# A change to a kernel

A Trainium2 kernel in raw Bass. Each change is traced through the code before it is run; then its result is given, and at the end why.

## The inputs

From the reference program:

~~~python
D_MODEL = 1024
BATCH = 1
SEQ = 512
DEPTH = 2
DEC_BATCH = 8
DEC_SEQ = 1
PAST_LEN = 256
PAGE_SIZE = 128
GROUP_W = D_MODEL // 4
HEAD_DIM = 64
N_HEADS_A = GROUP_W // HEAD_DIM
N_KV_HEADS = N_HEADS_A
N_IDX_HEADS = 8
IDX_DIM = 32
TOPK_MAX = 256
Q_BLOCK = 128
ROPE_THETA = 500000.0
B_W = GROUP_W
B_CONV = 3
C_W = GROUP_W
C_CONV = 31
D_HEAD_DIM = 64
D_HEADS = GROUP_W // D_HEAD_DIM
D_W = D_HEADS * D_HEAD_DIM
D_GROUPS = 2
D_STATE = 128
D_CONV = 4
D_XBC = D_W + 2 * D_GROUPS * D_STATE
SSD_CHUNK = 128
A_W = N_HEADS_A * HEAD_DIM
KV_W = N_KV_HEADS * HEAD_DIM
MIX_W = A_W + B_W + C_W + D_W
IN_SIZES = (A_W, KV_W, KV_W, N_IDX_HEADS * IDX_DIM, IDX_DIM, N_IDX_HEADS, B_W, B_W, B_W, 2 * C_W, D_W, D_XBC, D_HEADS)
IN_W = sum(IN_SIZES)
D_FF = -(-8 * D_MODEL // (3 * 256)) * 256
RMS_EPS = 1e-6
LN_EPS = 1e-5
kernel_name = 'hybrid_dsa_conv_ssd_decoder_step'
~~~

The reference program's inputs, by name, type and shape:

~~~text
x_prompt: float32 [1, 512, 1024]
x_sample: float32 [8, 1, 1024]
cache_k: float32 [2, 20, 128, 4, 64]
cache_v: float32 [2, 20, 128, 4, 64]
cache_kidx: float32 [2, 20, 128, 32]
page_table: int32 [8, 2]
state_bconv: float32 [2, 8, 2, 256]
state_cconv: float32 [2, 8, 30, 256]
state_dconv: float32 [2, 8, 3, 768]
state_ssm: float32 [2, 8, 4, 64, 128]
w_in: float32 [2, 1024, 3372]
w_out: float32 [2, 1024, 1024]
g_pre_mix: float32 [2, 1024]
g_post_mix: float32 [2, 1024]
g_pre_ffn: float32 [2, 1024]
g_post_ffn: float32 [2, 1024]
bconv_w: float32 [2, 3, 256]
cconv_w: float32 [2, 31, 256]
cconv_b: float32 [2, 256]
cln_g: float32 [2, 256]
cln_b: float32 [2, 256]
dconv_w: float32 [2, 4, 768]
dconv_b: float32 [2, 768]
dt_bias: float32 [2, 4]
a_log: float32 [2, 4]
d_skip: float32 [2, 4]
d_norm: float32 [2, 256]
ffn_gate: float32 [2, 1024, 2816]
ffn_up: float32 [2, 1024, 2816]
ffn_down: float32 [2, 2816, 1024]
~~~

## The kernel

This version passes the check below. Parts that the changes do not touch are left out, as marked.

~~~python
from contextlib import ExitStack
import numpy as np
import concourse.bass as bass
from concourse import mybir
F32 = mybir.dt.float32
F32R = mybir.dt.float32r
I32 = mybir.dt.int32
ALU = mybir.AluOpType
ACT = mybir.ActivationFunctionType
AX = mybir.AxisListType
P = 128
D_MODEL, SEQ, DEPTH, NS, PAST, PAGE = 1024, 512, 2, 8, 256, 128
HEADS, HD, IH, ID = 4, 64, 8, 32
TOPK_PROMPT, TOPK_SAMPLE = 128, 64
THETA = 500000.0
B_CONV, C_CONV, D_CONV = 3, 31, 4
D_FF = 2816
N_STATE = 128
W = 256
T = SEQ + NS
HALF = T // 2
KC = D_MODEL // P
FFC = D_FF // P
# ... lines 24 to 32 left out
ROWS_A = [("g_pre_mix", 8), ("g_post_mix", 8), ("g_pre_ffn", 8), ("g_post_ffn", 8), ("bconv_w", 6),
          ("cconv_w", 62), ("cconv_b", 2), ("cln_g", 2), ("cln_b", 2), ("d_norm", 2)]
ROWS_B = [("dconv_w", 24), ("dconv_b", 6)]
AT = {}
for _rows, _base in ((ROWS_A, 0), (ROWS_B, sum(n for _, n in ROWS_A))):
    for _name, _n in _rows:
        AT[_name] = _base
        _base += _n
NA_ROWS, NB_ROWS = sum(n for _, n in ROWS_A), sum(n for _, n in ROWS_B)
CONST = {}
# ... lines 43 to 75 left out
    a, _ = CONST["eps"]
    c[:, a], c[:, a + 1] = RMS_EPS, LN_EPS
    return c
def hybrid_decoder(nc, d, out):
# ... lines 80 to 90 left out
    def sem(name):
        sems.append(ctx.enter_context(nc.semaphore(name)))
        return sems[-1]
    with ctx:
# ... lines 95 to 99 left out
        all_par = sb("all_par", [P, DEPTH, NA_ROWS + NB_ROWS])
        par = sb("par", [P, 1, NA_ROWS + NB_ROWS])
        small = sb("small", [P, 64])
        pages = sb("pages", [1, 2 * NS], I32)
# ... lines 104 to 106 left out
        ctx_b = sb("ctx_b", [P, 2, NS, B_CONV])
        ctx_c = sb("ctx_c", [P, 2, NS, C_CONV])
        ctx_d = sb("ctx_d", [P, 6, NS, D_CONV])
# ... lines 110 to 116 left out
        u_hi, u_lo = over("u_hi", "u", 0, [P, KC, T]), over("u_lo", "side", 0, [P, KC, T])
        hid_hi, hid_lo = over("hid_hi", "hid", 0, [P, FFC, T]), over("hid_lo", "arena", 0, [P, FFC, T])
        y_lo = [over(f"y_lo{k}", *(("hid", (12 + k) * T) if k < 6 else ("ya", (k - 6) * T)), [P, 1, T]) for k in range(KC)]
# ... lines 120 to 125 left out
        PS = ctx.enter_context(nc.psum_tensor("PS", [P, 8, 512], F32))
        def view(t, at, *dims):
            n = int(np.prod(dims))
            v = t[:, at:at + n]
            names = "abcd"[:len(dims)]
            if len(dims) == 1:
                return v
            return v.rearrange(f"p ({' '.join(names)}) -> p {' '.join(names)}",
                               **{k: m for k, m in zip(names[:-1], dims[:-1])})
# ... lines 135 to 137 left out
        def pcol(name, i):
            return par[:, 0, AT[name] + i:AT[name] + i + 1]
        ident, ones = const("ident"), const("ones")
        feat = view(hid, 0, 18, T)
        BX, GB, GC, GA, GG, ZG, XBC = 0, 2, 4, 6, 8, 10, 12
# ... lines 143 to 155 left out
        squares = view(arena, 3744, KC, T)
        rows_of = [[view(arena, 4096 + (2 * l + q) * P, P) for q in range(2)] for l in range(DEPTH)]
        rows_cc, rows_cb, rows_cd = view(arena, 8160, 2, W), view(arena, 8672, W), view(arena, 8928, 3 * W)
        h_t = view(arena, 2048, HEADS, HD)
        read_c = view(arena, 0, HEADS, SEQ)
        decay = view(arena, 3744, 4 * QT, P)
        ecs = view(arena, 5792, HEADS, SEQ)
        xb_tok = view(arena, 7840, QT, 2 * W)
        xw = view(arena, 9888, QT, W)
        scaled = view(arena, 0, KC, T)
# ... lines 166 to 171 stand in the diff
        dt_rows = view(side, 3120, 2, HEADS, HD)[0:NS]
        temp = view(side, 4096, 4, T)
        ki_cache = view(side, 6176, 2 * NS, ID)
        prod_i = view(side, 6688, 512)
# ... lines 176 to 191 left out
        pool_tmp = [arena[:, 10928:11440], sb("pool_tmp", [P, SEQ])[:, :]]
# ... lines 193 to 205 left out
        def pair(i):
            return PS[:, 2 * i:2 * i + 2, 0:HALF]
        def bank(i):
            return PS[:, i, :]
        def halves(ap):
            return ap.rearrange("p (h n) -> p h n", h=2)
        def row(t, l):
            return t[bass.ds(l, 1)]
        const_in, rows_in, sample_in = sem("const_in"), sem("rows_in"), sem("sample_in")
        params_in, params_turned = sem("params_in"), sem("params_turned")
# ... lines 216 to 229 stand in the diff
                        for name, n in rows:
                            src = d[name][l:l + 1]
                            src = src.rearrange("o (c p) -> (o c) p", p=P) if src.ndim == 2 else \
# ... lines 233 to 268 stand in the diff
        tails_stored, ssm_in = sem("tails_stored"), sem("ssm_in")
# ... lines 270 to 277 left out
        m_scaled_ready, m_hi_ready, m_lo_ready = sem("m_scaled_ready"), sem("m_hi_ready"), sem("m_lo_ready")
# ... lines 279 to 285 stand in the diff
        feat_summed, feat_ready = sem("feat_summed"), sem("feat_ready")
        dec_pe, dec_dve, dec_max, dec_exp, dec_out = (sem("dec_pe"), sem("dec_dve"), sem("dec_max"), sem("dec_exp"),
# ... lines 288 to 293 left out
        vec, pool_step, conv_c_done, conv_c_started = sem("vec"), sem("pool_step"), sem("conv_c_done"), sem("conv_c_started")
        conv_d_done, conv_d_act, segments, dec_rows = (sem("conv_d_done"), sem("conv_d_act"), sem("segments"),
# ... lines 296 to 300 left out
        decd_pe, decd_dve, decd_act = sem("decd_pe"), sem("decd_dve"), sem("decd_act")
        glu_act, gate_in, tails_turned, tails_ready = (sem("glu_act"), sem("gate_in"), sem("tails_turned"),
                                                       sem("tails_ready"))
        ssm_done = sem("ssm_done")
        cln_pe, cln_act, cln_dve = sem("cln_pe"), sem("cln_act"), sem("cln_dve")
        dn_pe, dn_act, dn_dve = sem("dn_pe"), sem("dn_act"), sem("dn_dve")
        b_done = sem("b_done")
        out_summed, out_ready = sem("out_summed"), sem("out_ready")
        raw_in = [sem(f"raw_in{i}") for i in range(4)]
        part_hi, part_lo = sem("part_hi"), sem("part_lo")
        u_scaled, u_hi_ready, u_lo_ready = sem("u_scaled"), sem("u_hi_ready"), sem("u_lo_ready")
        gate_summed, up_summed, gate_ready = sem("gate_summed"), sem("up_summed"), sem("gate_ready")
        hidden_made, hidden_hi, hidden_lo = sem("hidden_made"), sem("hidden_hi"), sem("hidden_lo")
        y_hi_ready, y_lo_ready = sem("y_hi_ready"), sem("y_lo_ready")
        down_part, down_ready = sem("down_part"), sem("down_ready")
# ... lines 316 to 318 left out
        GU0 = KC
        DN0 = GU0 + 2 * FFC
        DOWN_PARTS = [(0, 6), (6, 6), (12, 5), (17, 5)]
        feat_tiles = []
        for s in FEAT_SLABS:
            for c in range(2):
                feat_tiles.append((s, c))
# ... lines 326 to 331 stand in the diff
            with nc.Block() as block:
                @block.sync
                def _(sp):
                    l = layer
                    def slab(n, w):
                        if n >= 2:
                            sp.wait_ge(slab_lo, n - 1)
                        sp.dma_start(slab_raw[n % 2][:, :, 0:w], cols("w_in", n * W, w)).then_inc(slab_in[n % 2], 16)
# ... lines 340 to 378 left out
                    def gate_up(j, col):
                        src = row(d["ffn_up" if j % 2 else "ffn_gate"], l)\
                            .rearrange("o (k p) n -> p (o k) n", p=P)[:, :, bass.ds(col, P)]
                        sp.dma_start(raw[j], src).then_inc(raw_in[j], 16)
                    with sp.Fori(0, FFC // 2) as i:
                        for j in range(4):
                            sp.wait_ge(part_lo, i * 4 + (GU0 + j - 3))
                            gate_up(j, i * (2 * P) + (j // 2) * P)
                    def down(q, col):
                        k, n = DOWN_PARTS[q]
                        src = row(d["ffn_down"], l).rearrange("o (k p) n -> p (o k) n", p=P)[:, k:k + n, bass.ds(col, P)]
                        sp.dma_start(raw[q][:, 0:n, :], src).then_inc(raw_in[q], 16)
                    with sp.Fori(0, KC) as m:
                        for q in range(4):
                            sp.wait_ge(part_lo, m * 4 + (DN0 + q - 3))
# ... lines 394 to 417 stand in the diff
                        if s == 2:
                            pe.wait_ge(root_ready, 1)
                            pe.wait_ge(states_in, 64)
                            per = 4 * (C_CONV - 1)
# ... lines 422 to 437 left out
                        for t in range(QT + 1):
                            m = P if t < QT else NS
                            to = bank(2 + g % 6)[0:m, 0:w]
# ... lines 441 to 592 left out
                    for c in range(QT):
                        to = bank(6 + c % 2)
# ... lines 595 to 600 left out
                    for c in range(QT):
# ... lines 602 to 614 left out
                        for h in range(HEADS):
                            r = HD * (h % 2)
                            to = bank(2 + h // 2)[r:r + HD, c * P:(c + 1) * P]
                            last = pe.matmul(to, xb_tok[:, c, h * HD:(h + 1) * HD], decay[:, h * QT + c, :],
                                             start=True, stop=(c == 0))
# ... lines 620 to 626 stand in the diff
                                for h in range(2):
                                    last = pe.matmul(pair(0)[:, h, :], ones, feat[:, GG + k, h * HALF:(h + 1) * HALF],
                                                     start=(k == 0), stop=(k == 1))
                            last.then_inc(cln_pe, 1)
                    pe.wait_ge(cln_act, 2)
                    for k in range(2):
                        for h in range(2):
                            last = pe.matmul(pair(0)[:, h, :], ones, temp[:, k, h * HALF:(h + 1) * HALF],
# ... lines 635 to 641 left out
                    for q in range(4):
                        last = pe.transpose(bank(4)[0:NS, q * P:(q + 1) * P], dc[:, 2 + q, SEQ:T], ident)
                    last.then_inc(decd_pe, 1)
                    pe.wait_ge(decd_dve, 1)
                    for b in range(NS):
                        if b >= 2:
# ... lines 648 to 697 stand in the diff
                        if s == 4:
# ... lines 699 to 701 left out
                        act.copy(tw_hi[s % 2][:, :, 0:w], slab_raw[s % 2][:, :, 0:w]).then_inc(slab_hi, 1)
                    slab_upper(0)
                    root_of(0, pair(0), 1.0 / D_MODEL, 0)
                    for k in range(KC):
                        act.wait_ge(m_scaled_ready, k + 1)
                        act.copy(u_hi[:, k, :], m_scaled[:, k, :]).then_inc(m_hi_ready, 1)
# ... lines 708 to 710 left out
                    for s in range(N_TOK):
                        w = W if s < 4 else ID + IH
                        for t in range(QT + 1):
                            act.wait_ge(tok_summed, g + 1)
                            if t < QT:
                                to = (tok_q, tok_k, tok_v, tok_qi, kiw)[s][:, t, :]
                            else:
                                to = tok8[:, s * W:s * W + w]
# ... lines 719 to 830 left out
                    for c in range(2):
                        act.activation(feat[:, GG + c, :], feat[:, GG + c, :], ACT.Silu, bias=pcol("cln_b", c))\
                           .then_inc(cln_act, 1)
                    act.wait_ge(tails_stored, layer * (16 * N_TAILS) + 16 * N_TAILS)
                    act.wait_ge(cln_act, 5)
                    y_upper(4, feat[:, GG:GG + 2, :])
                    act.wait_ge(dn_dve, 1)
                    for c in range(2):
                        act.activation(temp[:, 2 + c, :], feat[:, ZG + c, :], ACT.Square).then_inc(dn_act, 1)
                    act.wait_ge(dn_pe, 1)
                    act.activation(halves(root[:, :]), pair(1), ACT.Sqrt, bias=const("eps")[:, 0:1], scale=1.0 / W)\
                       .then_inc(dn_act, 1)
                    act.wait_ge(dn_dve, 3)
                    y_upper(6, feat[:, ZG:ZG + 2, :])
# ... lines 845 to 852 stand in the diff
                        act.activation(squares[:, k, :], x[:, k, :], ACT.Square).then_inc(squares_ready, 1)
                    root_of(2, pair(1), 1.0 / D_MODEL, 0)
                    for k in range(KC):
                        act.wait_ge(u_scaled, k + 1)
                        act.copy(u_hi[:, k, :], scaled[:, k, :]).then_inc(u_hi_ready, 1)
                    act.wait_ge(stored, layer * (16 * N_SSM) + 16 * N_SSM)
                    def hidden_tile(i, c, next_n):
                        for q, summed in ((0, gate_summed), (1, up_summed)):
                            part = GU0 + 2 * c + q + 2
                            upper(part, summed, i * 2 + (c + 1), i * 16 + 16 * (part // 4 + 1), next_n)
                            if q == 0:
                                act.activation(halves(hid_gate[:, c, :]), pair(2 * c), ACT.Silu).then_inc(gate_ready, 1)
                        act.wait_ge(hidden_made, i * 2 + (c + 1))
                        act.copy(hid_hi[:, bass.ds(i * 2 + c, 1), :], hid_f[:, c:c + 1, :]).then_inc(hidden_hi, 1)
# ... lines 867 to 872 left out
                    def down_tile(i, c, parts):
                        for q in parts:
                            part = DN0 + 4 * c + q + 2
# ... lines 876 to 878 left out
                        act.copy(u[:, bass.ds(i * 2 + c, 1), :].rearrange("p o (h n) -> p (o h) n", h=2), pair(c))\
                           .then_inc(down_ready, 1)
                        act.activation(ffn_squares[:, bass.ds(i * 2 + c, 1), :].rearrange("p o (h n) -> p (o h) n", h=2),
                                       pair(c), ACT.Square).then_inc(down_ready, 1)
                    with act.Fori(0, KC // 2 - 1) as i:
                        down_tile(i, 0, range(4))
                        down_tile(i, 1, range(4))
# ... lines 886 to 891 stand in the diff
                    def step(ins):
                        ins.then_inc(vec, 1)
                        made[0] += 1
                    def settle():
                        dve.wait_ge(vec, made[0])
                    def normalise(n, gain, to, made_sem, hi_sem, lo_sem, lower):
# ... lines 898 to 1073 left out
                    dve.tensor_scalar(self_p[0:32, :], const("sample_of_row")[0:32, :], p_row[0:32, 256:257], None, ALU.mult)\
                       .then_inc(dec_dve, 1)
# ... lines 1076 to 1081 stand in the diff
                        s = score[:, blk - 1, 0:keys]
                        dve.wait_ge(idx_rect, n + 1)
                        if h == 0:
                            dve.tensor_scalar(s, rect[:, n % 2, 0:keys], w, None, ALU.mult).then_inc(idx_added, 1)
                        else:
                            dve.wait_ge(idx_added, n)
                            dve.scalar_tensor_tensor(s, rect[:, n % 2, 0:keys], w, s, ALU.mult, ALU.add).then_inc(idx_added, 1)
                    dve.wait_ge(idx_added, len(IDX))
# ... lines 1090 to 1108 stand in the diff
                            dve.tensor_tensor(feat[:, GA + c, :], feat[:, GA + c, :], feat[:, GG + c, :], ALU.mult).then_inc(gate_in, 1)
                        dve.wait_ge(gate_in, 2)
                        for c in range(2):
                            step(dve.tensor_copy(ctx_c[:, c, :, C_CONV - 1], feat[:, GA + c, SEQ:T]))
                        settle()
# ... lines 1114 to 1120 stand in the diff
                            step(dve.max(chunk_best[:, blk - 1, :], score[:, blk - 1, 0:(blk + 1) * P]))
                        settle()
# ... lines 1123 to 1125 left out
                    settle()
                    for blk in range(1, QT):
# ... lines 1128 to 1153 stand in the diff
                    dve.wait_ge(gate_in, 4)
# ... lines 1155 to 1166 stand in the diff
                        w = pcol("cconv_w", 2 * (C_CONV - 1 - back))
                        acc = feat[:, GG, back:SEQ]
                        if back:
                            settle()
                            step(dve.scalar_tensor_tensor(acc, feat[:, GA, 0:SEQ - back], w, acc, ALU.mult, ALU.add))
                        else:
                            step(dve.tensor_scalar(acc, feat[:, GA, 0:SEQ], w, pcol("cconv_b", 0), ALU.mult, ALU.add))
# ... lines 1174 to 1199 left out
                    dve.sem_inc(conv_c_done, 1)
                    def lower(part, count, n=KC):
                        dve.wait_ge(part_hi, count)
                        dve.tensor_tensor(w_lo[part % 2][:, 0:n, :], raw[part % 4][:, 0:n, :],
                                          w_hi[part % 2][:, 0:n, :].bitcast(F32), ALU.subtract).then_inc(part_lo, 1)
                    def y_lower(k, source):
                        dve.wait_ge(y_hi_ready, k // 2 + 1)
                        for c in range(2):
                            dve.tensor_tensor(y_lo[k + c][:, 0, :], source[:, c, :], u_hi[:, k + c, :].bitcast(F32), ALU.subtract)\
# ... lines 1209 to 1214 stand in the diff
                    dve.wait_ge(dt_pe, 6)
# ... lines 1216 to 1224 left out
                    dve.sem_inc(dt_dve, 1)
# ... lines 1226 to 1236 left out
                    for c in range(QT):
                        dve.wait_ge(ssd_act, HEADS + 1 + c)
                        dve.tensor_tensor(xw[:, c, :].rearrange("p (h c) -> p h c", c=HD),
                                          xb_tok[:, c, 0:W].rearrange("p (h c) -> p h c", c=HD),
                                          we4[:, c, :].unsqueeze(2).broadcast_to([P, HEADS, HD]), ALU.mult).then_inc(ssd_dve, 1)
# ... lines 1242 to 1250 left out
                    settle()
# ... lines 1252 to 1258 stand in the diff
                                step(dve.scalar_tensor_tensor(f, pair(0), -1.0 / W, f, ALU.mult, ALU.add))
                            settle()
                            dve.sem_inc(cln_dve, 1)
# ... lines 1262 to 1265 left out
                        else:
                            end = ecs[:, :, (c + 1) * P - 1].unsqueeze(2).broadcast_to([P, HEADS, HD])
                            step(dve.tensor_tensor(h_t, h_t, end, ALU.mult))
                            settle()
                            dve.tensor_tensor(flat_h, flat_h, new, ALU.add).then_inc(state_dve, 1)
# ... lines 1271 to 1360 left out
                def _(pool):
# ... lines 1362 to 1381 left out
                    for t, name in ((bconv_sample, "state_bconv"), (cconv_sample, "state_cconv"), (dconv_sample, "state_dconv")):
# ... lines 1383 to 1409 stand in the diff
                                              (tail_d, 3, dconv_prompt, dconv_sample)):
# ... lines 1411 to 1414 left out
                    pool.dma_start(row(ssm_prompt, l)[0:1, 0].rearrange("o (c h) p n -> (h p) (o c) n", c=2), ssm_rows)\
# ... lines 1416 to 1421 stand in the diff
                    pool.wait_ge(stored, layer * (16 * N_SSM) + 16 * N_SSM)
# ... lines 1423 to 1427 left out
        with nc.Block() as block:
            @block.tensor
            def _(pe):
                for t in range(QT + 1):
                    m = P if t < QT else NS
                    for q in range(2):
                        n = 2 * t + q
                        if n >= 8:
                            pe.wait_ge(y_copied, n - 7)
                        for c in range(4):
                            last = pe.transpose(bank(n % 8)[0:m, c * P:(c + 1) * P], x[:, 4 * q + c, t * P:t * P + m], ident)
                        last.then_inc(y_turned, 1)
            @block.vector
            def _(dve):
                for t in range(QT + 1):
                    m = P if t < QT else NS
                    for q in range(2):
                        dve.wait_ge(y_turned, 2 * t + q + 1)
                        dve.tensor_copy(y_rows[0:m, t, 512 * q:512 * (q + 1)], bank((2 * t + q) % 8)[0:m, :]).then_inc(y_copied, 1)
            @block.sync
            def _(sp):
                for t in range(QT + 1):
                    sp.wait_ge(y_copied, 2 * t + 2)
                    to = y_prompt[0, t * P:(t + 1) * P, :] if t < QT else y_sample.rearrange("b s f -> (b s) f")
                    sp.dma_start(to, y_rows[0:P if t < QT else NS, t, :]).then_inc(y_stored, 16)
                sp.wait_ge(y_stored, 16 * (QT + 1))
# ... lines 1454 to 1478 left out
~~~

## The check

Each version is built for the chip and then run in the instruction-level simulator with its race detector on. The run must end, and the outputs must be finite and agree with the reference within bounds. A version can fail by a data race, a semaphore race, a deadlock, NaN or inf, wrong values, a read of memory that it has not written, or a refusal by the build. The simulator fills memory that was never written with NaN and refuses most reads of bytes that still belong to an earlier tile. The race detector takes semaphore waits and drains, with what follows from them, as order. Queue order serves between TensorE's matmuls and transposes, except in the row-tile case below; on another engine it does not order a compute instruction's write after an earlier compute instruction's read, whatever the distance. It also counts as data races, when nothing orders them, two engines on one PSUM bank and 32-partition quadrant, reads included; two matmuls from different row tiles of one tiling mode into one bank and quadrant; and two Pool instructions in which different Q7 cores both read or both write the same 16 partitions, the cores being counted from each operand's start partition. A wait on an engine's compute instruction covers its earlier compute instructions. Most reads of SBUF or PSUM bytes last written under another tensor's name are refused, padding included.

## Change 1, to the kernel above

~~~diff
--- before.py
+++ after.py
@@ -166,6 +166,7 @@
         m_scaled = view(arena, 3744, KC, T)
         hid_gate, hid_f = ya, view(side, KC * T, 2, T)
         ffn_squares = view(side, 0, KC, T)
+        OUT_PAIR = [0, 2, 3, 1]
         mix = view(hid, 0, KC, T)
         k_cache = view(side, 0, 2 * NS, W)
         dc = view(side, 0, 6, T)
@@ -216,14 +217,16 @@
         x_turned, x_copied, x8_turned = sem("x_turned"), sem("x_copied"), sem("x8_turned")
         x_rows = view(arena, 0, QT, D_MODEL)
         x8 = side[0:NS, 0:D_MODEL]
+        x_squares = u
+        pages_in, x_squared, x_summed = sem("pages_in"), sem("x_squared"), sem("x_summed")
         with nc.Block() as block:
             @block.sync
             def _(sp):
+                sp.dma_start(x8, d["x_sample"].rearrange("b s f -> (b s) f")).then_inc(sample_in, 16)
                 sp.dma_start(cst[:, :], d["constants"]).then_inc(const_in, 16)
                 for t in range(QT):
                     sp.dma_start(x_rows[:, t, :], d["x_prompt"][0, t * P:(t + 1) * P, :]).then_inc(rows_in, 16)
-                sp.dma_start(x8, d["x_sample"].rearrange("b s f -> (b s) f")).then_inc(sample_in, 16)
-                sp.dma_start(pages[:, :], d["page_table"].rearrange("(o b) g -> o (b g)", o=1)).then_inc(sample_in, 16)
+                sp.dma_start(pages[:, :], d["page_table"].rearrange("(o b) g -> o (b g)", o=1)).then_inc(pages_in, 16)
                 for l in range(DEPTH):
                     for rows, tile in zip((ROWS_A, ROWS_B), rows_of[l]):
                         at = 0
@@ -233,36 +236,49 @@
                                 src.rearrange("o t (c p) -> (o t c) p", p=P)
                             sp.dma_start(tile[at:at + n, :], src).then_inc(params_in, 16)
                             at += n
-                sp.wait_ge(sample_in, 32)
+                sp.wait_ge(pages_in, 16)
             @block.tensor
             def _(pe):
                 pe.wait_ge(const_in, 16)
+                pe.wait_ge(sample_in, 16)
+                for c in range(KC):
+                    last = pe.transpose(bank(7)[:, c * NS:(c + 1) * NS], x8[:, c * P:(c + 1) * P], ident[0:NS, 0:NS])
+                last.then_inc(x8_turned, 1)
                 pe.wait_ge(rows_in, 16 * QT)
                 for c in range(KC):
+                    if c == 7:
+                        pe.wait_ge(x_copied, 1)
                     for t in range(QT):
                         last = pe.transpose(bank(c)[:, t * P:(t + 1) * P], x_rows[:, t, c * P:(c + 1) * P], ident)
                     last.then_inc(x_turned, 1)
-                pe.wait_ge(sample_in, 32)
-                pe.wait_ge(x_copied, 1)
-                for c in range(KC):
-                    last = pe.transpose(bank(0)[:, c * NS:(c + 1) * NS], x8[:, c * P:(c + 1) * P], ident[0:NS, 0:NS])
-                last.then_inc(x8_turned, 1)
                 pe.wait_ge(params_in, 16 * DEPTH * (len(ROWS_A) + len(ROWS_B)))
-                pe.wait_ge(x_copied, DEPTH + 1)
+                pe.wait_ge(x_copied, DEPTH + 3)
                 for l in range(DEPTH):
-                    pe.transpose(bank(1 + l)[:, 0:NA_ROWS], rows_of[l][0][0:NA_ROWS, :], ident[0:NA_ROWS, 0:NA_ROWS])
-                    pe.transpose(bank(1 + l)[:, NA_ROWS:NA_ROWS + NB_ROWS], rows_of[l][1][0:NB_ROWS, :],
+                    pe.transpose(bank(2 + l)[:, 0:NA_ROWS], rows_of[l][0][0:NA_ROWS, :], ident[0:NA_ROWS, 0:NA_ROWS])
+                    pe.transpose(bank(2 + l)[:, NA_ROWS:NA_ROWS + NB_ROWS], rows_of[l][1][0:NB_ROWS, :],
                                  ident[0:NB_ROWS, 0:NB_ROWS]).then_inc(params_turned, 1)
+                for k in range(KC):
+                    pe.wait_ge(x_squared, k + 1)
+                    for h in range(2):
+                        last = pe.matmul(pair(0)[:, h, :], ones, x_squares[:, k, h * HALF:(h + 1) * HALF],
+                                         start=(k == 0), stop=(k == KC - 1))
+                last.then_inc(x_summed, 1)
+                pe.wait_ge(x_summed, 1)
+            @block.scalar
+            def _(act):
+                for k in range(KC):
+                    act.wait_ge(x_copied, k + 2)
+                    act.activation(x_squares[:, k, :], x[:, k, :], ACT.Square).then_inc(x_squared, 1)
             @block.vector
             def _(dve):
+                dve.wait_ge(x8_turned, 1)
+                dve.tensor_copy(x[:, :, SEQ:T], view(PS[:, 7, :], 0, KC, NS)).then_inc(x_copied, 1)
                 for c in range(KC):
                     dve.wait_ge(x_turned, c + 1)
                     dve.tensor_copy(x[:, c, 0:SEQ], bank(c)).then_inc(x_copied, 1)
-                dve.wait_ge(x8_turned, 1)
-                dve.tensor_copy(x[:, :, SEQ:T], view(PS[:, 0, :], 0, KC, NS)).then_inc(x_copied, 1)
                 for l in range(DEPTH):
                     dve.wait_ge(params_turned, l + 1)
-                    dve.tensor_copy(all_par[:, l, :], bank(1 + l)[:, 0:NA_ROWS + NB_ROWS]).then_inc(x_copied, 1)
+                    dve.tensor_copy(all_par[:, l, :], bank(2 + l)[:, 0:NA_ROWS + NB_ROWS]).then_inc(x_copied, 1)
                 dve.wait_ge(x_copied, KC + 1 + DEPTH)
         nc.all_engine_barrier()
         kv_stored, stored, state_copied = sem("kv_stored"), sem("stored"), sem("state_copied")
@@ -279,7 +295,7 @@
         params_ready = sem("params_ready")
         states_turned, states_ready = sem("states_turned"), sem("states_ready")
         squares_ready, sums_ready, root_ready = sem("squares_ready"), sem("sums_ready"), sem("root_ready")
-        x_updated = sem("x_updated")
+        x_updated, added = sem("x_updated"), sem("added")
         tok_summed, tok_ready = sem("tok_summed"), sem("tok_ready")
         rope_done, turn_done, turned_ready = sem("rope_done"), sem("turn_done"), sem("turned_ready")
         rows_spread, rows_used = sem("rows_spread"), sem("rows_used")
@@ -326,6 +342,7 @@
         FEAT_AT = {sc: i for i, sc in enumerate(feat_tiles)}
         def feat_count(*chunks):
             return 1 + max(FEAT_AT[(c // 2, c % 2)] for c in chunks)
+        CONV_C_EARLY = 5
         STEPS = [(blk, h) for blk in range(QT) for h in range(HEADS)]
         IDX = [(blk, h) for blk in range(1, QT) for h in range(IH)]
         with nc.Fori(0, DEPTH) as layer:
@@ -394,24 +411,30 @@
                             down(q, m * P)
                 @block.tensor
                 def _(pe):
-                    def sum_squares(to, ready, first, each, squares=squares):
+                    def sum_squares(to, ready, first):
                         for k in range(KC):
-                            pe.wait_ge(ready, first + each * (k + 1))
+                            pe.wait_ge(ready, first + k + 1)
                             for h in range(2):
                                 last = pe.matmul(to[:, h, :], ones, squares[:, k, h * HALF:(h + 1) * HALF],
                                                  start=(k == 0), stop=(k == KC - 1))
                         last.then_inc(sums_ready, 1)
+                    def sum_added(to, squares, n, ready, value):
+                        for k, (s, v) in ((0, (added, n)), (KC - 1, (ready, value))):
+                            pe.wait_ge(s, v)
+                            for h in range(2):
+                                last = pe.matmul(to[:, h, :], ones, squares[:, k, h * HALF:(h + 1) * HALF],
+                                                 start=(k == 0), stop=(k > 0))
+                        last.then_inc(sums_ready, 1)
                     chunks = lambda t, n=KC: [t[:, k, :] for k in range(n)]
-                    def split_product(to, part, a_hi, a_lo, ks, first, last):
+                    def split_product(to, part, a_hi, a_lo, ks, first, last, base=0):
                         whi, wlo = w_hi[part % 2], w_lo[part % 2]
-                        for n, k in enumerate(ks):
-                            begin, end = first and n == 0, last and n == len(ks) - 1
+                        for k in ks:
+                            begin, end = first and k == ks[0], last and k == ks[-1]
                             for w, a in ((whi, a_hi), (whi, a_lo), (wlo, a_hi)):
                                 for h in range(2):
-                                    ins = pe.matmul(to[:, h, :], w[:, n, :], a[k][:, h * HALF:(h + 1) * HALF],
+                                    ins = pe.matmul(to[:, h, :], w[:, k - base, :], a[k][:, h * HALF:(h + 1) * HALF],
                                                     start=(begin and w is whi and a is a_hi), stop=(end and w is wlo))
                         return ins
-                    sum_squares(pair(0), squares_ready, 0, 1)
                     g = 0
                     for s in range(N_TOK):
                         w = W if s < 4 else ID + IH
@@ -620,7 +643,7 @@
                             if c >= 1:
                                 last = pe.matmul(to, h_t[:, h, :], read_c[:, h, c * P:(c + 1) * P], start=False, stop=True)
                         last.then_inc(state_pe, 1)
-                        if c == 1:
+                        if c == 2:
                             pe.wait_ge(cln_dve, 1)
                             pe.wait_ge(conv_c_done, 2)
                             for k in range(2):
@@ -648,50 +671,71 @@
                             pe.wait_ge(decd_dve, b)
                         pe.matmul(bank(4 + b % 2), ident[0:NS, b:b + 1].broadcast_to([NS, P]), bc_rows,
                                   start=True, stop=True).then_inc(decd_pe, 1)
+                    y_lows = [t[:, 0, :] for t in y_lo]
+                    pe.wait_ge(cln_act, 3)
+                    pe.wait_ge(decd_dve, NS + 1)
+                    pe.wait_ge(y_lo_ready, 4)
+                    pe.wait_ge(part_lo, 1)
+                    split_product(pair(OUT_PAIR[0]), 0, chunks(u_hi), y_lows, range(4), True, False)
                     pe.wait_ge(dn_act, 2)
                     for c in range(2):
                         for h in range(2):
                             last = pe.matmul(pair(1)[:, h, :], ones, temp[:, 2 + c, h * HALF:(h + 1) * HALF],
                                              start=(c == 0), stop=(c == 1))
                     last.then_inc(dn_pe, 1)
-                    pe.wait_ge(cln_act, 3)
+                    pe.wait_ge(y_lo_ready, 6)
+                    split_product(pair(OUT_PAIR[0]), 0, chunks(u_hi), y_lows, range(4, 6), False, False)
+                    pe.wait_ge(part_lo, 2)
+                    split_product(pair(OUT_PAIR[1]), 1, chunks(u_hi), y_lows, range(6), True, False)
+                    pe.wait_ge(y_lo_ready, KC)
+                    for m in range(2):
+                        split_product(pair(OUT_PAIR[m]), m, chunks(u_hi), y_lows, range(6, KC), False, True)\
+                            .then_inc(out_summed, 1)
                     pe.wait_ge(dn_act, 3)
-                    pe.wait_ge(y_lo_ready, KC)
-                    for m in range(KC):
+                    for m in range(2, KC):
                         if m >= 4:
                             pe.wait_ge(out_ready, 2 * (m - 3))
                         pe.wait_ge(part_lo, m + 1)
-                        split_product(pair(m % 4), m, chunks(u_hi), [t[:, 0, :] for t in y_lo], range(KC), True, True)\
+                        split_product(pair(OUT_PAIR[m % 4]), m, chunks(u_hi), y_lows, range(KC), True, True)\
                             .then_inc(out_summed, 1)
                     pe.wait_ge(out_ready, 2 * 5)
-                    sum_squares(pair(0), out_ready, 0, 2)
-                    pe.wait_ge(out_ready, 2 * 6)
-                    sum_squares(pair(1), squares_ready, KC, 1)
+                    sum_added(pair(0), squares, KC - 2, out_ready, 2 * KC)
+                    pe.wait_ge(out_ready, 2 * KC)
+                    sum_squares(pair(1), squares_ready, 0)
                     pe.wait_ge(out_ready, 2 * KC)
                     pe.wait_ge(root_ready, 3)
-                    pe.wait_ge(u_lo_ready, KC)
-                    with pe.Fori(0, FFC // 2) as i:
+                    def hidden_product(i, c, q, summed):
+                        pe.wait_ge(part_lo, i * 4 + (GU0 + 2 * c + q + 1))
+                        split_product(pair(2 * c + q), q, chunks(u_hi), chunks(u_lo), range(KC), True, True).then_inc(summed, 1)
+                    pe.wait_ge(part_lo, GU0 + 1)
+                    for k in range(KC):
+                        pe.wait_ge(u_lo_ready, k + 1)
+                        last = split_product(pair(0), 0, chunks(u_hi), chunks(u_lo), [k], k == 0, k == KC - 1)
+                    last.then_inc(gate_summed, 1)
+                    hidden_product(0, 0, 1, up_summed)
+                    hidden_product(0, 1, 0, gate_summed)
+                    hidden_product(0, 1, 1, up_summed)
+                    with pe.Fori(1, FFC // 2) as i:
                         for c in range(2):
                             for q, summed in ((0, gate_summed), (1, up_summed)):
-                                pe.wait_ge(part_lo, i * 4 + (GU0 + 2 * c + q + 1))
-                                split_product(pair(2 * c + q), q, chunks(u_hi), chunks(u_lo), range(KC), True, True).then_inc(summed, 1)
+                                hidden_product(i, c, q, summed)
                     pe.wait_ge(hidden_lo, FFC)
                     with pe.Fori(0, KC // 2) as i:
                         for c in range(2):
                             pe.wait_ge(down_ready, i * 4 + (2 * c + 2))
                             for q, (k, n) in enumerate(DOWN_PARTS):
                                 pe.wait_ge(part_lo, i * 8 + (DN0 + 4 * c + q + 1))
-                                split_product(pair(c), q, chunks(hid_hi, FFC), chunks(hid_lo, FFC), range(k, k + n), q == 0, q == 3)\
+                                split_product(pair(c), q, chunks(hid_hi, FFC), chunks(hid_lo, FFC), range(k, k + n), q == 0, q == 3, k)\
                                     .then_inc(down_part, 1)
-                    sum_squares(pair(2), down_ready, 4, 2, ffn_squares)
+                    sum_added(pair(2), ffn_squares, 2 * (KC - 2), down_ready, 2 * KC + 4)
+                    sum_squares(pair(0), squares_ready, KC)
                 @block.scalar
                 def _(act):
                     def root_of(n, sums, scale, eps):
-                        act.wait_ge(sums_ready, n + 1)
+                        if n:
+                            act.wait_ge(sums_ready, n)
                         act.activation(halves(root[:, :]), sums, ACT.Sqrt, bias=const("eps")[:, eps:eps + 1], scale=scale)\
                            .then_inc(root_ready, 1)
-                    for k in range(KC):
-                        act.activation(squares[:, k, :], x[:, k, :], ACT.Square).then_inc(squares_ready, 1)
                     def slab_upper(s):
                         w = W if s < 4 else ID + IH + HEADS
                         act.wait_ge(slab_in[s % 2], 16 * (s // 2 + 1))
@@ -845,8 +889,8 @@
                     for m in range(KC):
                         act.wait_ge(out_summed, m + 1)
                         upper(m + 2, out_summed, m + 1, 16 * ((m + 2) // 4 + 1))
-                        act.copy(halves(mix[:, m, :]), pair(m % 4)).then_inc(out_ready, 1)
-                        act.activation(halves(squares[:, m, :]), pair(m % 4), ACT.Square).then_inc(out_ready, 1)
+                        act.copy(halves(mix[:, m, :]), pair(OUT_PAIR[m % 4])).then_inc(out_ready, 1)
+                        act.activation(halves(squares[:, m, :]), pair(OUT_PAIR[m % 4]), ACT.Square).then_inc(out_ready, 1)
                     root_of(1, pair(0), 1.0 / D_MODEL, 0)
                     for k in range(KC):
                         act.wait_ge(x_updated, k + 1)
@@ -886,6 +930,9 @@
                     down_tile(KC // 2 - 1, 0, range(4))
                     down_tile(KC // 2 - 1, 1, range(2))
                     root_of(3, pair(2), 1.0 / D_MODEL, 0)
+                    for k in range(KC):
+                        act.wait_ge(x_updated, KC + k + 1)
+                        act.activation(squares[:, k, :], x[:, k, :], ACT.Square).then_inc(squares_ready, 1)
                 @block.vector
                 def _(dve):
                     made = [0]
@@ -1076,6 +1123,38 @@
                     dve.wait_ge(dec_pe, 3)
                     step(dve.tensor_copy(p_col.rearrange("p g m -> p (g m)"), bank(7)[:, 0:64]))
                     dve.tensor_copy(self_pt[0:NS, :], bank(7)[0:NS, 64:96]).then_inc(dec_dve, 1)
+                    def conv(to, source, name, chunk, taps, bias, chunks):
+                        w = lambda tap: pcol(name, tap * chunks + chunk)
+                        if bias is None:
+                            step(dve.tensor_scalar(to[:, 0:SEQ], source[:, 0:SEQ], w(taps - 1), None, ALU.mult))
+                        else:
+                            step(dve.tensor_scalar(to[:, 0:SEQ], source[:, 0:SEQ], w(taps - 1), bias, ALU.mult, ALU.add))
+                        for back in range(1, taps):
+                            settle()
+                            step(dve.scalar_tensor_tensor(to[:, back:SEQ], source[:, 0:SEQ - back], w(taps - 1 - back),
+                                                          to[:, back:SEQ], ALU.mult, ALU.add))
+                    def conv8(to, window, name, taps, chunks, scratch, bias):
+                        w = par[:, 0, AT[name]:AT[name] + taps * chunks].rearrange("p (t c) -> p c t", c=chunks)
+                        pr = scratch[:, 0:chunks * NS * taps].rearrange("p (c b t) -> p c b t", b=NS, t=taps)
+                        for c in range(chunks):
+                            step(dve.tensor_tensor(pr[:, c], window[:, c], w[:, c].unsqueeze(1).broadcast_to([P, NS, taps]), ALU.mult))
+                        settle()
+                        for c in range(chunks):
+                            step(dve.tensor_reduce(to[:, c, SEQ:T], pr[:, c], AX.X, ALU.add))
+                        settle()
+                        if bias is not None:
+                            for c in range(chunks):
+                                step(dve.tensor_scalar(to[:, c, SEQ:T], to[:, c, SEQ:T], pcol(bias, c), None, ALU.add))
+                            settle()
+                    dve.wait_ge(feat_ready, feat_count(*range(XBC, XBC + 6)))
+                    for c in range(6):
+                        step(dve.tensor_copy(ctx_d[:, c, :, D_CONV - 1], feat[:, XBC + c, SEQ:T]))
+                    settle()
+                    conv8(dc, ctx_d, "dconv_w", D_CONV, 6, prod_i, "dconv_b")
+                    for c in range(6):
+                        conv(dc[:, c, :], feat[:, XBC + c, :], "dconv_w", c, D_CONV, pcol("dconv_b", c), 6)
+                    settle()
+                    dve.sem_inc(conv_d_done, 1)
                     for n, (blk, h) in enumerate(IDX):
                         keys = (blk + 1) * P
                         w = kiw[:, blk, ID + h:ID + h + 1]
@@ -1090,19 +1169,6 @@
                     for blk in range(1, QT):
                         own = score[:, blk - 1, blk * P:(blk + 1) * P]
                         step(dve.tensor_tensor(own, own, const("future"), ALU.add))
-                    def conv8(to, window, name, taps, chunks, scratch, bias):
-                        w = par[:, 0, AT[name]:AT[name] + taps * chunks].rearrange("p (t c) -> p c t", c=chunks)
-                        pr = scratch[:, 0:chunks * NS * taps].rearrange("p (c b t) -> p c b t", b=NS, t=taps)
-                        for c in range(chunks):
-                            step(dve.tensor_tensor(pr[:, c], window[:, c], w[:, c].unsqueeze(1).broadcast_to([P, NS, taps]), ALU.mult))
-                        settle()
-                        for c in range(chunks):
-                            step(dve.tensor_reduce(to[:, c, SEQ:T], pr[:, c], AX.X, ALU.add))
-                        settle()
-                        if bias is not None:
-                            for c in range(chunks):
-                                step(dve.tensor_scalar(to[:, c, SEQ:T], to[:, c, SEQ:T], pcol(bias, c), None, ALU.add))
-                            settle()
                     def gate_c():
                         dve.wait_ge(feat_ready, feat_count(GA, GA + 1, GG, GG + 1))
                         for c in range(2):
@@ -1114,7 +1180,7 @@
                         conv8(feat[:, GG:GG + 2, :], ctx_c, "cconv_w", C_CONV, 2, prod_i, "cconv_b")
                         dve.sem_inc(cln_dve, 1)
                     for r in range(TOPK_PROMPT // 8):
-                        if r == 6:
+                        if r == 4:
                             gate_c()
                         settle()
                         for blk in range(1, QT):
@@ -1128,26 +1194,6 @@
                         s = score[:, blk - 1, 0:(blk + 1) * P]
                         step(dve.tensor_scalar(s, s, TAKEN, MASKED, ALU.not_equal, ALU.mult))
                     settle()
-                    def conv(to, source, name, chunk, taps, bias, chunks):
-                        w = lambda tap: pcol(name, tap * chunks + chunk)
-                        if bias is None:
-                            step(dve.tensor_scalar(to[:, 0:SEQ], source[:, 0:SEQ], w(taps - 1), None, ALU.mult))
-                        else:
-                            step(dve.tensor_scalar(to[:, 0:SEQ], source[:, 0:SEQ], w(taps - 1), bias, ALU.mult, ALU.add))
-                        for back in range(1, taps):
-                            settle()
-                            step(dve.scalar_tensor_tensor(to[:, back:SEQ], source[:, 0:SEQ - back], w(taps - 1 - back),
-                                                          to[:, back:SEQ], ALU.mult, ALU.add))
-                    dve.wait_ge(feat_ready, feat_count(*range(XBC, XBC + 6)))
-                    for c in range(6):
-                        step(dve.tensor_copy(ctx_d[:, c, :, D_CONV - 1], feat[:, XBC + c, SEQ:T]))
-                    settle()
-                    conv8(dc, ctx_d, "dconv_w", D_CONV, 6, prod_i, "dconv_b")
-                    for c in range(6):
-                        conv(dc[:, c, :], feat[:, XBC + c, :], "dconv_w", c, D_CONV, pcol("dconv_b", c), 6)
-                    settle()
-                    dve.sem_inc(conv_d_done, 1)
-                    dve.wait_ge(dec_pe, 4)
                     dve.wait_ge(feat_ready, feat_count(GC, GC + 1, BX, BX + 1, GB, GB + 1))
                     for c in range(2):
                         dve.tensor_tensor(feat[:, GC + c, :], feat[:, GC + c, :], feat[:, BX + c, :], ALU.mult).then_inc(gate_in, 1)
@@ -1155,12 +1201,6 @@
                     for c in range(2):
                         step(dve.tensor_copy(ctx_b[:, c, :, B_CONV - 1], feat[:, GC + c, SEQ:T]))
                     settle()
-                    conv8(feat[:, BX:BX + 2, :], ctx_b, "bconv_w", B_CONV, 2, prod_i, None)
-                    for c in range(2):
-                        conv(feat[:, BX + c, :], feat[:, GC + c, :], "bconv_w", c, B_CONV, None, 2)
-                    settle()
-                    for c in range(2):
-                        dve.tensor_tensor(feat[:, BX + c, :], feat[:, BX + c, :], feat[:, GB + c, :], ALU.mult).then_inc(b_done, 1)
                     taps_left = list(range(C_CONV))
                     def conv_c_tap():
                         back = taps_left.pop(0)
@@ -1209,6 +1249,12 @@
                                .then_inc(y_lo_ready, 1)
                     lower(0, 1)
                     lower(1, 2)
+                    conv8(feat[:, BX:BX + 2, :], ctx_b, "bconv_w", B_CONV, 2, prod_i, None)
+                    for c in range(2):
+                        conv(feat[:, BX + c, :], feat[:, GC + c, :], "bconv_w", c, B_CONV, None, 2)
+                    settle()
+                    for c in range(2):
+                        dve.tensor_tensor(feat[:, BX + c, :], feat[:, BX + c, :], feat[:, GB + c, :], ALU.mult).then_inc(b_done, 1)
                     dve.wait_ge(dt_pe, 1)
                     cs4, dt4, we4 = (t.rearrange("p (c h) -> p c h", h=HEADS) for t in (cst_tok, dt_tok, w_end))
                     step(dve.tensor_copy(cst_tok, bank(6)[:, 0:QT * HEADS]))
@@ -1252,7 +1298,7 @@
                     dve.sem_inc(ssd_dve, 1)
                     flat_h = h_t.rearrange("p h c -> p (h c)")
                     for c in range(QT):
-                        if c == 2:
+                        if c == 3:
                             dve.wait_ge(cln_pe, 1)
                             for k in range(2):
                                 f = halves(feat[:, GG + k, :])
@@ -1383,27 +1429,30 @@
                         n = t.shape[2]
                         pool.dma_start(row(t, l)[:, :, 0:n - 1].rearrange("o b t c -> (o b) t c"),
                                        row(d[name], l)[:, :, 1:n].rearrange("o b t c -> (o b) t c")).then_inc(state_copied, 16)
+                    def conv_c_tap(back):
+                        w = pcol("cconv_w", 2 * (C_CONV - 1 - back) + 1)
+                        acc = feat[:, GG + 1, back:SEQ]
+                        if back == 0:
+                            pool.tensor_scalar(acc, feat[:, GA + 1, 0:SEQ], w, pcol("cconv_b", 1), ALU.mult, ALU.add)\
+                                .then_inc(pool_step, 1)
+                            return
+                        tap = pool_tmp[back % 2][:, back:SEQ]
+                        pool.tensor_scalar(tap, feat[:, GA + 1, 0:SEQ - back], w, None, ALU.mult).then_inc(pool_step, 1)
+                        pool.wait_ge(pool_step, 2 * back)
+                        pool.tensor_tensor(acc, acc, tap, ALU.add).then_inc(pool_step, 1)
                     for f in range(2, len(feat_tiles)):
                         tile_lower(f)
+                        if f == len(feat_tiles) - CONV_C_EARLY:
+                            pool.wait_ge(gate_in, 2)
+                            pool.wait_ge(cln_dve, 1)
+                        if f >= len(feat_tiles) - CONV_C_EARLY:
+                            conv_c_tap(f - len(feat_tiles) + CONV_C_EARLY)
                     pool.wait_ge(feat_summed, len(feat_tiles))
                     pool.dma_start(ssm, row(d["state_ssm"], l).rearrange("o b (c h) p n -> (h p) (o b c) n", c=2))\
                         .then_inc(ssm_in, 16)
-                    pool.wait_ge(gate_in, 2)
-                    pool.wait_ge(cln_dve, 1)
-                    made, c = 1, 1
-                    w = lambda tap: pcol("cconv_w", 2 * tap + c)
-                    pool.tensor_scalar(feat[:, GG + c, 0:SEQ], feat[:, GA + c, 0:SEQ], w(C_CONV - 1), pcol("cconv_b", c),
-                                       ALU.mult, ALU.add).then_inc(pool_step, 1)
-                    for back in range(1, C_CONV):
-                        tap = pool_tmp[back % 2][:, back:SEQ]
-                        pool.tensor_scalar(tap, feat[:, GA + c, 0:SEQ - back], w(C_CONV - 1 - back),
-                                           None, ALU.mult).then_inc(pool_step, 1)
-                        made += 1
-                        pool.wait_ge(pool_step, made)
-                        acc = feat[:, GG + c, back:SEQ]
-                        pool.tensor_tensor(acc, acc, tap, ALU.add).then_inc(pool_step, 1)
-                        made += 1
-                    pool.wait_ge(pool_step, made)
+                    for back in range(CONV_C_EARLY, C_CONV):
+                        conv_c_tap(back)
+                    pool.wait_ge(pool_step, 2 * C_CONV - 1)
                     pool.sem_inc(conv_c_done, 1)
                     pool.wait_ge(tails_ready, 4)
                     for src, lo, t_p, t_s in ((tail_b, 2, bconv_prompt, bconv_sample), (tail_c, 30, cconv_prompt, cconv_sample),
@@ -1416,6 +1465,14 @@
                         .then_inc(stored, 16)
                     pool.wait_ge(ssm_done, 1)
                     pool.dma_start(row(ssm_sample, l).rearrange("o b (c h) p n -> (h p) (o b c) n", c=2), ssm).then_inc(stored, 16)
+                    def add_squares(squares, n, ready, first):
+                        for m in range(1, KC - 1):
+                            pool.wait_ge(ready, first + 2 * (m + 1))
+                            if n + m > 1:
+                                pool.wait_ge(added, n + m - 1)
+                            pool.tensor_tensor(squares[:, 0, :], squares[:, 0, :], squares[:, m, :], ALU.add).then_inc(added, 1)
+                    add_squares(squares, 0, out_ready, 0)
+                    add_squares(ffn_squares, KC - 2, down_ready, 4)
                     pool.wait_ge(kv_stored, layer * (16 * N_KV) + 16 * N_KV)
                     pool.wait_ge(state_copied, layer * (16 * N_STATES) + 16 * N_STATES)
                     pool.wait_ge(tails_stored, layer * (16 * N_TAILS) + 16 * N_TAILS)
~~~

### Trace

1. Hunks, in order.
- `OUT_PAIR = [0, 2, 3, 1]` names PSUM pairs.
- The preamble loads `x8` first, gives `pages` the semaphore `pages_in`, turns `x8` through bank 7, puts parameters in banks 2 and 3, and adds squares of `x` in `u`, summed into pair 0.
- New semaphore `added`; new `CONV_C_EARLY = 5`.
- PE: `sum_added`, a `base` argument, the first sum of a layer removed, cln at `c == 2`, out products split, first gate product per chunk, a sum into pair 0 at the layer's end.
- Act: `root_of` waits for `n`, `OUT_PAIR`, squares of `x` at the end.
- DVE: conv d before the index loop, `gate_c` at `r == 4`, `dec_pe` 4 wait removed, conv b after `lower(1, 2)`, cln at `c == 3`.
- Pool: five conv taps among the feature tiles, and `add_squares`.

2. Preamble, bank 7. PE puts eight 8-column blocks in bank 7 and increments `x8_turned`; DVE copies them and makes `x_copied` 1. PE reaches `c == 7` and runs `pe.wait_ge(x_copied, 1)` before rewriting bank 7. DVE's chunk copies read banks 0 to 7 only after `x_turned`.

3. Do the parameters meet a copy? PE waits for `x_copied` of `DEPTH + 3` = 5, which is x8 plus chunks 0 to 3. Banks 0 to 3 have been read. Parameters take 2 and 3, squares take 0 and 1. DVE may still be reading 4 to 7, which are disjoint.

4. Act waits for `x_copied` of k+2: at k=0, x8 and chunk 0; at k=7 the value is 9, before the parameter copies. Both column ranges of `x[:, k, :]` are written. PE reads `x_squares[:, k]` after `x_squared` k+1, under the same name `u`. `pages_in` reaches 16 from one DMA. `sample_in` reaches 16 from one DMA, so no other increment can meet that wait. x8's identity slice is 8 by 8, matching its eight partitions.

5. Layer start. `root_of(0)` has no wait and reads pair 0. In layer 0 PE ended with `pe.wait_ge(x_summed, 1)` and then the all-engine barrier. PE's token tiles use `bank(2 + g % 6)`, so not banks 0 and 1, and `pe.wait_ge(root_ready, 1)` stands at `s == 2`. In layer 1 the sum comes from the last `sum_squares(pair(0), squares_ready, KC)`, whose `sums_ready` 4 nobody visibly awaits. Its order against the semaphore clear and act's read rests on the block's end and the lines 1423 to 1427, which are left out. Old code read `x` at the layer's start equally without a visible wait, but that alone does not settle it. This stays a risk.

6. Layer-end values. `squares_ready` gives 1 to 8 in the FFN norm and 9 to 16 at the end; PE uses first = 0 and then KC. Sums are numbered 1 (mix), 2 (x), 3 (ffn), 4 (next layer), and act waits 1, 2, 3. `x_updated` 9 to 16 comes from the second update. The last squares overwrite arena bytes of `hid_lo`; PE's reads of it precede `sums_ready` 3, hence `root_ready` 4 and `x_updated` 9. Pair 0 was read by act before those squares, so `squares_ready` covers it.

7. `add_squares`. For mix, m runs 1 to 6: m=1 waits `out_ready` 4, m=2 waits 6 and `added` 1, m=6 waits 14 and `added` 5. PE waits `added` 6, reads chunk 0, then waits `out_ready` 16 and reads chunk 7. For FFN, m=1 waits `down_ready` 8 and `added` 6, m=6 waits 18 and `added` 11; PE waits 12 and then 20. All eight chunks are counted once. Operands are SBUF, so legal on Pool, and every operand starts at partition 0, so each core stays on its own 16 partitions. Pool's reads of mix squares end before `added` 6, which leads to `sums_ready` 1 and so before act rewrites them.

8. Split out products. m=0 uses pair 0 with k 0..3, 4..5, 6..7: start only at k=0, stop only at k=7. m=1 uses pair 2 with 0..5 and 6..7. Pair 0 was last read by the cln root, covered by `cln_act` 3; banks 4 and 5 are covered by `decd_dve` NS+1, that is 9, one plus eight samples. m=2 takes pair 3, m=3 takes pair 1 after `dn_act` 3. m=4 waits `out_ready` 2 and m=7 waits 8, which covers m=3. `sum_added` takes pair 0 after `out_ready` 10, covering m=4; pair 1 is taken after 16.

9. Could act overwrite `mix` or `squares` earlier? `out_summed` 1 still follows `y_lo_ready` KC, so the y sources have been consumed. The remaining question is whether `y_lower(0)` and `y_lower(2)` precede DVE's `dn_act` waits; those calls are in lines left out.

10. Gate product. `[k]` with `k == 0` and `k == KC - 1` gives one start and one stop. Parts GU0+1 to GU0+4 are awaited for i=0, then i=1 awaits 4+GU0+1; the last i is 10. `down` passes `base` k, so weight indices run 0..5, 0..5, 0..4, 0..4, as before.

11. Cln one chunk later. PE at `c == 2` increments `state_pe` first, then waits `cln_dve` 1 and `conv_c_done` 2 and sums. DVE needs that sum at c=3, after its own c=2 step. PE's c=3 needs only c=2's state. No cycle appears.

12. Pool taps. Back 0 makes `pool_step` 1; back 1 makes 2, waits 2, adds to 3; back 5 waits 10; the last leaves 61 = `2 * C_CONV - 1`. A temporary's reuse two taps later follows the wait 2(back-1), above the add at 2·back-3.

13. Deadlock with features? There are 18 tiles; Pool lowers f=13 and then waits `gate_in` 2. DVE reaches `gate_c` only after waiting for XBC features. Those must lie in the first 14 tiles, GA and GG too. `FEAT_SLABS` is left out. DVE's old order of use, GA/GG, XBC, then GC/BX/GB, is compatible with it, though not proof.

14. Conv d before the index: `dc` covers side 0 to 3119, over `k_cache`; the sample scores read from it lead to `p_row`, already produced. Its scratch `prod_i` stands beyond it. `conv` and `conv8` are now defined before first use. Whether act evacuates features before its index work, and whether `rect` shares those bytes, stands in lines left out.

15. Conv b now follows `lower(0, 1)` and `lower(1, 2)`, which wait on act's `part_hi`. If act awaited `b_done` before those parts, there would be a cycle; act's lines are left out. The removed `dec_pe` 4 wait guarded nothing among the printed following writes: `feat`, `ctx_b` and `prod_i`, with `prod_i` already rewritten by conv d before that wait.

16. Weighing. Every printed count closes. The riskiest new access is act's waitless read of pair 0, closed in layer 0 by `pe.wait_ge(x_summed, 1)` and the barrier, and in layer 1 by the end of the block as far as can be seen. Second comes a deadlock through DVE's reordered waits in steps 13 to 15. The forecast is a pass.

Verdict before the run: it passes the check (chance of passing: 66 in 100).

### Result

The version passed the check.

## Why change 1 passed

A near version failed with a semaphore race:

~~~text
SemaphoreRace: PE (I-116) waits for semaphore $102 sample_in >= 16, which can be met by SP (I-80) (incremented it to 16) and also by SP (I-86) (incremented it to 32): on hardware the wait may pass after either.
~~~

From that version to this one:

~~~diff
--- before.py
+++ after.py
@@ -219,5 +219,5 @@
         x8 = side[0:NS, 0:D_MODEL]
         x_squares = u
-        x_squared, x_summed = sem("x_squared"), sem("x_summed")
+        pages_in, x_squared, x_summed = sem("pages_in"), sem("x_squared"), sem("x_summed")
         with nc.Block() as block:
             @block.sync
@@ -227,5 +227,5 @@
                 for t in range(QT):
                     sp.dma_start(x_rows[:, t, :], d["x_prompt"][0, t * P:(t + 1) * P, :]).then_inc(rows_in, 16)
-                sp.dma_start(pages[:, :], d["page_table"].rearrange("(o b) g -> o (b g)", o=1)).then_inc(sample_in, 16)
+                sp.dma_start(pages[:, :], d["page_table"].rearrange("(o b) g -> o (b g)", o=1)).then_inc(pages_in, 16)
                 for l in range(DEPTH):
                     for rows, tile in zip((ROWS_A, ROWS_B), rows_of[l]):
@@ -237,5 +237,5 @@
                             sp.dma_start(tile[at:at + n, :], src).then_inc(params_in, 16)
                             at += n
-                sp.wait_ge(sample_in, 32)
+                sp.wait_ge(pages_in, 16)
             @block.tensor
             def _(pe):
~~~

The easiest place to break is PE's new early wait, `pe.wait_ge(sample_in, 16)`, which must mean that `x8` has landed before the transposes read it. It does, because `sample_in` now has one contributor, the `x8` DMA. The page table increments its own semaphore, in `sp.dma_start(pages[:, :], ...).then_inc(pages_in, 16)`, and SP waits with `sp.wait_ge(pages_in, 16)`.

In the near version both DMAs incremented `sample_in`. The message says that the wait for 16 "can be met by SP (I-80)" and "also by SP (I-86) (incremented it to 32)". These are likely the `x8` and `pages` loads. Issuing `x8` first does not settle which of them meets the wait. By the Trainium skill's DMA page, completion is not FIFO per issuing engine, and two DMAs in flight on one semaphore can fill each other's count.

The kernel before the change also shared the semaphore, but PE and SP both waited for 32, the full total, which needs both DMAs. Lowering PE's wait to 16 is what made the split, or an order that puts the page load's increment after that wait or after the `x8` load's increment, necessary. The deciding rule comes from the message, and the skill page agrees.

The trace in hindsight. The forecast was right. Step 4 decided the case: it states that `sample_in` and `pages_in` each get 16 from one DMA, so no other increment can meet the wait. It does not say that DMA issue order would have failed to protect a shared semaphore, and step 16 ranks another access as the riskiest. Steps 5, 9, 13, 14 and 15 rested on left-out lines; the pass settles for the simulator the waitless read of pair 0 in layer 1, the order of the feature tiles, the move of conv d over `k_cache`, and the possible cycle through `part_hi` and `b_done`. The pass does not settle any of these for a chip. No second fault was named.

To carry over. When a change lets a consumer wait for only part of a DMA semaphore's total, list every DMA that increments it and is ordered neither after that wait nor after the increments that the wait counts; unless those needed are the only ones on the list, the other DMA needs such an order or its own semaphore, and issue order alone is not such an order.
